# A change to a kernel

A Trainium2 kernel in raw Bass. Each change is traced through the code before it is run; then its result is given, and at the end why.

## The inputs

From the reference program:

~~~python
D_MODEL = 1024
BATCH = 1
SEQ = 512
DEPTH = 2
DEC_BATCH = 8
DEC_SEQ = 8
PAST_LEN = 1024
PAGE_SIZE = 128
D_A = D_MODEL // 2
CONV_W = 3
HD_B = 64
D_B = D_MODEL // 2
H_B = D_B // HD_B
R_W = 64
R_A = 64
R_G = 128
N_SHIFT = 3 * D_B + R_W + R_A + R_G
LNX_EPS = 64e-5
H_C = 4
DH_C = 64
Q_W = 2 * H_C * DH_C
K_W = 2 * H_C * DH_C
D_C = H_C * 2 * DH_C
SUBLN_EPS = 1e-5
Q_BLOCK = 128
N_IN = 3 * D_A + N_SHIFT + Q_W + K_W + D_C + 3 * D_MODEL
D_FF = 2816
NORM_EPS = 1e-6
kernel_name = 'hybrid_conv_rwkv7_diffattn_decoder_step'
~~~

The reference program's inputs, by name, type and shape:

~~~text
x_prompt: float32 [1, 512, 1024]
x_sample: float32 [8, 8, 1024]
cache_k: float32 [2, 80, 128, 8, 64]
cache_v: float32 [2, 80, 128, 4, 128]
state_wkv: float32 [2, 8, 8, 64, 64]
state_shift: float32 [2, 8, 1792]
state_conv: float32 [2, 8, 2, 512]
page_table: int32 [8, 8]
ffn1_norm: float32 [2, 1024]
ffn1_w_gate: float32 [2, 1024, 2816]
ffn1_w_up: float32 [2, 1024, 2816]
ffn1_w_down: float32 [2, 2816, 1024]
mix_norm: float32 [2, 1024]
w_in: float32 [2, 1024, 7936]
conv_w: float32 [2, 3, 512]
tm_mu: float32 [2, 1792]
w_up_w: float32 [2, 64, 512]
w0: float32 [2, 512]
a_up_w: float32 [2, 64, 512]
a0: float32 [2, 512]
g_up_w: float32 [2, 128, 512]
k_k: float32 [2, 512]
k_a: float32 [2, 512]
r_k: float32 [2, 8, 64]
lnx_w: float32 [2, 512]
lnx_b: float32 [2, 512]
lam_q1: float32 [2, 64]
lam_k1: float32 [2, 64]
lam_q2: float32 [2, 64]
lam_k2: float32 [2, 64]
subln_w: float32 [2, 128]
w_branch_a: float32 [2, 512, 1024]
w_branch_b: float32 [2, 512, 1024]
w_branch_c: float32 [2, 512, 1024]
w_out: float32 [2, 1024, 1024]
ffn2_norm: float32 [2, 1024]
ffn2_w_gate: float32 [2, 1024, 2816]
ffn2_w_up: float32 [2, 1024, 2816]
ffn2_w_down: float32 [2, 2816, 1024]
final_norm: float32 [1024]
~~~

## The kernel

This version passes the check below. Parts that the changes do not touch are left out, as marked.

~~~python
import math
from contextlib import ExitStack
import numpy as np
import concourse.bass as bass
from concourse import mybir
F32 = mybir.dt.float32
F32R = mybir.dt.float32r
I32 = mybir.dt.int32
ALU = mybir.AluOpType
ACT = mybir.ActivationFunctionType
AX = mybir.AxisListType
ds = bass.ds
P = 128
L = 2
D = 1024
KD = D // P
# ... lines 17 to 20 left out
TP, NB, TS = 512, 8, 8
NS = NB * TS
NT = TP + NS
NH = NT // 2
DB = 512
CB = DB // P
NSHIFT = 3 * DB + 256
CZ = NSHIFT // P
N_IN = 3 * DB + NSHIFT + 3 * DB + 3 * D
COL_Z = 3 * DB // P
COL_Q = COL_Z + CZ
COL_G = COL_Q + 3 * CB
PAST, PAGE = 1024, 128
NPG = PAST // PAGE
HC, MAPS = 4, 8
W = 64
# ... lines 37 to 42 stand in the diff
for _n, _c in (("ffn1_norm", KD), ("mix_norm", KD), ("ffn2_norm", KD), ("tm_mu", CZ), ("w0", CB), ("a0", CB),
               ("k_k", CB), ("k_a", CB), ("r_k", CB), ("lnx_w", CB), ("lnx_b", CB), ("conv_w", 3 * CB), ("subln_w", 1)):
    VEC[_n] = (_at, _c)
    _at += _c
NVEC = _at
def shape_constants():
    p = np.arange(P)
    half = p // W
# ... lines 51 to 65 left out
    new = np.full((P, NB, NS), NEG)
# ... lines 67 to 91 left out
class Steps:
    def __init__(self, sem, stage, book, new):
        self.sem, self.stage, self.book, self.new = sem, stage, book, new
# ... lines 95 to 105 left out
    def did(self, ins, name=None):
        ins.then_inc(self.sem, 1)
        self.n += 1
        if name is not None:
            assert self.new.get((self.stage, name), self.n) == self.n, (self.stage, name)
            self.new[(self.stage, name)] = self.n
    def own(self, eng):
        v = self.credit + self.n
        if self.it is not None:
            v = self.it * self.per + v
        elif v == 0:
            return
        eng.wait_ge(self.sem, v)
    def at(self, name):
        return self.credit + self.book.get((self.stage, name), 1)
    def wait(self, eng, name, it=0):
        v = self.credit + self.book.get((self.stage, name), 1)
        per = self.book.get((self.stage, "per"), 0)
        if not isinstance(it, int) or it:
            v = it * per + v
        eng.wait_ge(self.sem, v)
class Weights:
    def __init__(self, core, steps, given):
        self.core = core
        self.A, self.V, self.Q = steps
        self.given = given
        self.order, self.place_of = [], {}
        self.loads = []
# ... lines 134 to 137 left out
        self.next = {}
# ... lines 139 to 152 left out
        core = self.core
# ... lines 154 to 174 left out
    def low(self, dve):
# ... lines 176 to 180 left out
        hi, lo = (t[n % 3][:, 0:tile.shape[1], :] for t in (self.core.slot_hi, self.core.slot_lo))
        dve.wait_ge(self.A.sem, self.A.at(f"hi{key}"))
# ... lines 183 to 186 left out
class Sevens:
    def __init__(self, core, weights, steps, tag, before):
        self.core, self.weights, self.tag, self.before = core, weights, tag, before
        self.A, self.V, self.Q, self.G = steps
        self.at = {}
# ... lines 192 to 202 left out
        self.at[p] = (n11, n12, n21, n22, j22)
    def block(self, p, name):
        w, core = self.weights, self.core
# ... lines 206 to 234 left out
    def before_it(self, p):
        last = p - 2 if p == self.first + 1 else p - 1
        return last if last >= 0 else None
    def sums_t31(self, dve, p):
        core, V = self.core, self.V
# ... lines 240 to 249 left out
        core, V = self.core, self.V
# ... lines 251 to 259 left out
        for _ in range(2):
            self.weights.high(act)
    def vector_first(self, dve):
        for _ in range(2):
            self.weights.low(dve)
    def sum_t4(self, dve, p):
        core, V = self.core, self.V
# ... lines 267 to 270 left out
        core = self.core
# ... lines 272 to 276 left out
    def product(self, pe, p, name, left, out, start, ready=None):
        core = self.core
        pe.wait_ge(self.V.sem, self.V.at(f"lo{name}_{p}"))
        w_hi, w_lo = self.weights.pieces(f"{name}_{p}")
        operand = self.left(left)
        for c in range(4):
            if ready is not None:
                ready(c)
            hi, lo = operand(c)
# ... lines 286 to 301 left out
    def plain_pair(self, pe, p, given):
        core, V, tag = self.core, self.V, self.tag
        E, D = core.E[1], core.D[0]
        banks = ((E, "B11", 0), (D, "B12", 0), (E, "B21", 4), (D, "B22", 4))
        for n, (out, name, c0) in enumerate(banks):
# ... lines 307 to 311 left out
            w_hi, w_lo = self.weights.pieces(f"{name}_{p}")
# ... lines 313 to 322 left out
        V, tag = self.V, self.tag
# ... lines 324 to 343 left out
        core, tag, ahead = self.core, self.tag, lambda: self.weights.high(act)
# ... lines 345 to 362 left out
        core, V, tag, p = self.core, self.V, self.tag, self.first
        ahead = lambda: self.weights.low(dve)
        two = lambda t: t.rearrange("p (b t) -> p b t", b=2)
# ... lines 366 to 416 left out
    def __init__(self, core, l, which, weights, steps, first, tag, next_tag, before, next_vec, last=False, own_vec=None):
        super().__init__(core, weights, steps, tag, before)
        self.l, self.first, self.next_tag, self.next_vec, self.last = l, first, next_tag, next_vec, last
# ... lines 420 to 428 left out
        rows = lambda n: core.io[which + n].rearrange("l (c p) n -> p (l c) n", p=P)
# ... lines 430 to 447 left out
        self.after = f"ev{tag}1_{KD - 1}"
# ... lines 449 to 454 left out
        lo, hi = self.parts[b]
        key = self.down(h, j, b)
        V = self.V
# ... lines 458 to 465 left out
        w_hi, w_lo = self.weights.pieces(key)
# ... lines 467 to 476 left out
        core = self.core
# ... lines 478 to 500 left out
        core, ahead = self.core, lambda: self.weights.high(act)
# ... lines 502 to 544 left out
        core, c = self.core, ORDER[j]
# ... lines 546 to 562 left out
        core = self.core
# ... lines 564 to 568 left out
        core, V, ahead = self.core, self.V, lambda: self.weights.low(dve)
        r = core.rstd
        one, two = (slice(0, NH), slice(NH, NT))
# ... lines 572 to 634 left out
        core = self.core
# ... lines 636 to 646 left out
class Project(Sevens):
# ... lines 648 to 652 left out
        win = core.io["w_in"].rearrange("l (c p) n -> p (l c) n", p=P)[:, l * KD:(l + 1) * KD, :]
        tiles = [f + i for f, n in runs for i in range(n)]
        self.pairs = len(tiles) // 2
# ... lines 656 to 664 left out
        core, V = self.core, self.V
# ... lines 666 to 669 left out
        last = self.first + self.pairs - 1
# ... lines 671 to 702 left out
    def tile(self, p, s):
        return self.dest[:, 2 * (p - self.first) + s, :]
    def vector(self, dve, carried, follow):
        V, ahead = self.V, lambda: self.weights.low(dve)
        r = self.core.rstd
        one, two = (slice(0, NH), slice(NH, NT))
        def scale(p, s, t):
# ... lines 710 to 743 left out
class Merge:
    def __init__(self, core, l, y, y_hi, y_lo, m_hi, m_lo, tile, weights, steps, next_tag, next_vec):
        self.core, self.l, self.weights = core, l, weights
        self.y, self.y_hi, self.y_lo, self.m_hi, self.m_lo = y, y_hi, y_lo, m_hi, m_lo
        self.A, self.V, self.Q, self.G = steps
# ... lines 749 to 762 left out
        self.after = f"evm{KD - 2}"
        self.tag = "merge"
    def sync(self, sp):
        core, V = self.core, self.V
# ... lines 767 to 773 left out
    def products(self, pe, key, hi, lo, out, first, last, ready):
        pe.wait_ge(self.V.sem, self.V.at(f"lo{key}"))
        w_hi, w_lo = self.weights.pieces(key)
# ... lines 777 to 786 left out
        core, V = self.core, self.V
# ... lines 788 to 800 left out
        core, A, V = self.core, self.A, self.V
# ... lines 802 to 826 left out
        core, c = self.core, ORDER[j]
# ... lines 828 to 830 left out
    def gates_for(self, act, c):
        core = self.core
        rows = core.gates_d.rearrange("p (b c) t -> p b c t", b=3)
        act.dma_start(self.gates[c % 3][:], rows[:, :, c, :]).then_inc(core.gates_in[c % 3], 16)
    def scalar_first(self, act):
        for _ in range(2):
# ... lines 837 to 855 left out
    def vector(self, dve, carried, follow):
        core, A, V, Q = self.core, self.A, self.V, self.Q
        two = lambda t: t.rearrange("p (a t) -> p a t", a=2)
# ... lines 859 to 913 left out
class Core:
    def __init__(self, nc, ctx, io, book):
        self.nc, self.io, self.book, self.new = nc, io, book, {}
# ... lines 917 to 919 left out
        self.w_hi = sem("w_hi")
# ... lines 921 to 925 left out
        self.pe_steps, self.act_steps = sem("pe_steps"), sem("act_steps")
# ... lines 927 to 929 left out
        self.loads = [sem(f"loads{i}") for i in range(5)]
        self.stores = [sem(f"stores{i}") for i in range(2)]
        self.f_loaded = [sem("f_loaded0"), sem("f_loaded1")]
        self.f_hi, self.f_lo, self.f_done, self.f_out = sem("f_hi"), sem("f_lo"), sem("f_done"), sem("f_out")
        self.f_stored = [sem("f_stored0"), sem("f_stored1")]
# ... lines 935 to 944 left out
        at = BASE
# ... lines 946 to 950 left out
        self.ident = fixed("ident", [P, P])
        self.ones = fixed("ones", [P, P])
        self.halves = fixed("halves", [P, P])
# ... lines 954 to 956 left out
        self.eps = fixed("eps", [P, 4])
        self.pages = fixed("pages", [1, NB * NPG], I32)
        self.junk = fixed("junk", [P, 16])
        self.rstd = fixed("norm_rstd", [P, NT])
        assert at <= BASE + 5120
        at = BASE + 5120
        self.x_at = at
        self.x = fixed("x", [P, KD, NT])
        self.h_hi = fixed("h_hi", [P, KD, NT], F32R)
        self.h_lo = fixed("h_lo", [P, KD, NT], F32R)
# ... lines 967 to 972 left out
        half = 4 * 4 * P
# ... lines 974 to 982 left out
        self.s_hi = self.place("s_hi", [P, 4, 4, NH], self.s_at, F32R)
        self.s_lo = self.place("s_lo", [P, 4, 4, NH], self.s_at + s_bytes, F32R)
        self.s_raw = self.place("s_raw", [P, 4, 4, NH], self.s_at + s_bytes)
# ... lines 986 to 991 stand in the diff
    def place(self, name, shape, offset, dt=F32):
        return self.nc.alloc_sbuf_tensor_at(name, shape, dt, offset=offset)
    def region(self, prefix, at):
        here = [at]
        def tile(name, shape, dt=F32):
            t = self.place(f"{prefix}_{name}", shape, here[0], dt)
            here[0] += (4 * int(np.prod(shape[1:])) + 31) // 32 * 32
            assert here[0] <= LIMIT, (prefix, name, here[0])
            return t
        tile.at = here
        return tile
    def steps(self, sem, stage):
        return Steps(sem, stage, self.book, self.new)
# ... lines 1005 to 1017 left out
    def gate_tile(self, l, k):
        win = self.io["w_in"].rearrange("l (c p) n -> p (l c) n", p=P)
        return win[:, ds(l * KD, KD), (COL_G + k) * P:(COL_G + k + 1) * P]
    def split_hi(self, act, k, s, n=KD):
        act.wait_ge(self.w_loaded[s], 16 * k + 16)
        act.wait_ge(self.mm_done, 2 * k + s + 1)
        act.activation(self.whi[s][:, 0:n, :], self.raw[s][:, 0:n, :], ACT.Copy).then_inc(self.w_hi, 1)
    def split_lo(self, dve, k, s, n=KD):
        dve.wait_ge(self.w_hi, 2 * k + s + 1)
        dve.tensor_tensor(self.wlo[s][:, 0:n, :], self.raw[s][:, 0:n, :], self.whi[s][:, 0:n, :].bitcast(F32), ALU.subtract)\
           .then_inc(self.w_split, 1)
    def products(self, pe, k, s, hi, lo, out, bank_use=None, first=True, last=True, ready=None):
# ... lines 1030 to 1033 left out
        for c in range(chunks):
            if ready is not None:
                ready(c)
            w_hi, w_lo = self.whi[s][:, c, :], self.wlo[s][:, c, :]
# ... lines 1038 to 1044 left out
    def fill_load(self, sp, k, src):
        if k >= 2:
            sp.wait_ge(self.f_lo, k - 1)
        sp.dma_start(self.raw[k % 2][:], src).then_inc(self.f_loaded[k % 2], 16)
    def fill_hi(self, act, k):
        act.wait_ge(self.f_loaded[k % 2], 16 * (k // 2) + 16)
        if k >= 2:
            act.wait_ge(self.f_done, k - 1)
        act.activation(self.whi[k % 2][:], self.raw[k % 2][:], ACT.Copy).then_inc(self.f_hi, 1)
    def fill_lo(self, dve, k):
        dve.wait_ge(self.f_hi, k + 1)
        dve.tensor_tensor(self.wlo[k % 2][:], self.raw[k % 2][:], self.whi[k % 2][:].bitcast(F32), ALU.subtract)\
           .then_inc(self.f_lo, 1)
    def fill_products(self, pe, units):
        for k in range(units):
            pe.wait_ge(self.f_lo, k + 1)
            if k:
                pe.wait_ge(self.f_out, k)
            for c in range(KD):
                w_hi, w_lo = self.whi[k % 2][:, c, :], self.wlo[k % 2][:, c, :]
                for half in range(2):
# ... lines 1066 to 1070 left out
                    if c == KD - 1 and half == 1:
                        mm.then_inc(self.f_done, 1)
                    yield
    def fill_out(self, dve, k, stage):
        dve.wait_ge(self.f_done, k + 1)
        if k >= 2:
            dve.wait_ge(self.f_stored[k % 2], 16 * (k // 2))
        two = lambda t: t.rearrange("p (a t) -> p a t", a=2)
        dve.tensor_tensor(two(stage[k % 2][:]), self.D[1][:, :, 0:NH], two(self.rstd[:]), ALU.mult).then_inc(self.f_out, 1)
    def fill_store(self, sp, k, stage, dst, late=False):
        sp.wait_ge(self.f_out, k + 1)
        sp.dma_start(dst, stage[k % 2][:]).then_inc(self.late if late else self.f_stored[k % 2], 16)
    def fill_queue(self, sp, l, first, units, stage, late=False):
# ... lines 1084 to 1089 left out
        for i in range(2):
            sp.wait_ge(self.f_stored[i], 16 * ((units - late + 1 - i) // 2))
        yield
    @staticmethod
    def chase(eng, split, segments):
        k0 = 0
        for n, (pairs, unroll, finish, enter, *written) in enumerate(segments):
            last = n == len(segments) - 1
# ... lines 1098 to 1135 left out
    def tail_act(self, act, j, c, A, V, tag, vec, plain=False):
        one = lambda t: t[:, c, :]
        scale = vec[:, c:c + 1]
# ... lines 1139 to 1144 left out
    def tail_low(self, dve, c, A, V, tag, vec):
        one = lambda t: t[:, c, :]
        dve.wait_ge(A.sem, A.at(f"{tag}hi{c}"))
        V.did(dve.scalar_tensor_tensor(one(self.h_lo), one(self.x), vec[:, c:c + 1], one(self.h_hi).bitcast(F32),
                                       ALU.mult, ALU.subtract), f"{tag}lo{c}")
    def tail_acc(self, dve, j, A, V, tag):
        dve.wait_ge(A.sem, A.at(f"{tag}sq{j}"))
# ... lines 1152 to 1156 left out
        for half in range(2):
# ... lines 1158 to 1160 left out
    def stat_act(self, act, tag, A, Q):
        act.preload_act_table_set("sqrt_and_others")
        act.wait_ge(Q.sem, Q.at(f"{tag}stat"))
        A.did(act.activation(self.rstd[:].rearrange("p (a t) -> p a t", a=2), self.E[0][:, :, 0:NH], ACT.Sqrt,
                             bias=self.eps[:, 0:1], scale=1.0 / D), f"{tag}root")
# ... lines 1166 to 1201 left out
    def setup(self):
        nc, io, ev = self.nc, self.io, self.evac
        tile = self.region("setup", self.r0)
        rows = [tile(f"rows{l}", [P, P]) for l in range(L)]
# ... lines 1206 to 1209 left out
        A, V, Q, G = self.stage_steps("setup")
# ... lines 1211 to 1321 left out
                V.did(dve.tensor_tensor(lrow[:], lexp[:, L:2 * L], lexp[:, 0:L], ALU.subtract), "diff")
# ... lines 1323 to 1327 left out
    def stage_steps(self, stage, turns=False):
# ... lines 1329 to 1333 left out
    def early_pages(self):
        KB = 4 * NT
        at = [a for lo, hi in ((12, 24), (32, 36))
              for a in range(self.r0 + lo * KB, self.r0 + hi * KB - 4 * DB + 1, 4 * DB)]
        assert len(at) >= 2 * NPG
        return at
    def prompt_attention(self, l, proj, y, vtok, tile):
        nc, io = self.nc, self.io
        A, V, Q, G = self.stage_steps("prompt")
# ... lines 1343 to 1347 left out
        S = [tile(f"S{i}", [P, 2, TP]) for i in range(2)]
# ... lines 1349 to 1353 left out
        state = ring("state", [P, CB, NB * 2])
# ... lines 1355 to 1357 left out
        last = ring("last", [P, CB, 2 + NB * 2])
        rows_out = small("rows_out", [2 + NB * 2, DB])
        assert ring.at[0] <= self.x_at + 4 * KD * NT
        stage = [small(f"stage{i}", [P, NT]) for i in range(2)]
# ... lines 1362 to 1365 left out
        early = self.loads[2]
# ... lines 1367 to 1392 left out
        with nc.Block() as block:
            @block.sync
            def _(sp):
# ... lines 1396 to 1409 left out
                for k in range(fills):
# ... lines 1411 to 1419 left out
                    if k == fills - 3:
                        Gt.wait(sp, "conv1", HC // 2 - 1)
                        for t, pg in zip(first_keys, page):
                            sp.dma_start(t[:], ck[:, ds(l * pool_n + pg, 1), :].rearrange("t a n -> t (a n)")).then_inc(early, 16)
                next(queue)
                sp.wait_ge(early, 32 * NPG)
# ... lines 1426 to 1428 left out
            def _(pe):
# ... lines 1430 to 1443 left out
                A.wait(pe, "state")
# ... lines 1445 to 1485 left out
            def _(act):
                evac_kv(act, 0)
                Q.wait(act, "state")
# ... lines 1489 to 1491 left out
                for t in range(HC // 2):
                    At.loop(t)
                    def exp(u):
                        Vt.wait(act, f"negmax{u}", t)
                        At.own(act)
                        for m in range(2):
                            e = act.activation(S[u % 2][:, m, 0:keys(u)], S[u % 2][:, m, 0:keys(u)], ACT.Exp,
                                               bias=mx[u % 2][:, 2 + m:3 + m], scale=1.0, accum_out=ex[u % 2][:, m:m + 1])
                        At.did(e, f"exp{u}")
                    def out(u):
                        g, i = divmod(u, TP // P)
                        Qt.wait(act, f"pv{u}", t)
                        At.own(act)
                        At.did(act.activation(y[:, ds(t * 2 + (8 + g), 1), i * P:(i + 1) * P].rearrange("p a t -> p (a t)"),
                                              pv_bank, ACT.Copy), f"out{u}")
# ... lines 1507 to 1524 left out
            def _(dve):
# ... lines 1526 to 1528 left out
                dve.wait_ge(self.loads[0], 16)
                for t in range(HC // 2):
                    Vt.loop(t)
                    def maxima(u):
# ... lines 1533 to 1538 left out
                        bias = alibi[:, ds(t * 2 + g, 1), TP - n:TP].to_broadcast([P, 2, n])
# ... lines 1540 to 1568 left out
            def _(pool):
# ... lines 1570 to 1579 left out
                for h in range(HC):
# ... lines 1581 to 1592 left out
                    if h == 0:
                        A.wait(pool, "state")
# ... lines 1595 to 1624 left out
    def sample_attention(self, l, proj, y, vtok, tile):
        nc, io = self.nc, self.io
        A, V, Q, G = self.stage_steps("sample")
        KB, n_at = 4 * NT, HC * TS
        kt = tile("kt", [P, CB, PAST])
        past, new = tile("past", [P, PAST]), tile("new", [P, NB, NS])
        S = tile("S", [P, PAST + NS])
        qs = tile("qs", [P, CB, 32])
        comb = tile("comb", [P, 2, HC * TS])
        e0, e1 = tile("e0", [P, HC * TS]), tile("e1", [P, HC * TS])
        mx, ex = tile("mx", [P, 2]), tile("ex", [P, 2])
        at = tile("at", [P, (NPG + 1) * HC * TS])
        rows = tile("rows", [P, P])
        strip = lambda n: slice(32 * n, 32 * n + 32)
# ... lines 1639 to 1644 stand in the diff
        for a, b in ((self.r0 + 4 * KB, self.r0 + 8 * KB), (self.ring, self.r0)):
            places += range(a, b - 4 * DB + 1, 4 * DB)
        page = [self.place(f"page{i}", [P, DB], a) for i, a in enumerate(places[:4 * NPG])]
        kp, vp = ([page[(2 * w + s) * NPG:(2 * w + s + 1) * NPG] for s in range(2)] for w in range(2))
# ... lines 1649 to 1657 stand in the diff
                def page_loads(page, src, pages, loaded):
                    for j in range(NPG):
# ... lines 1660 to 1662 left out
                for b in range(NB):
                    if b == 1:
                        page[b] = self.page_numbers(sp, b, pool_n)
# ... lines 1666 to 1680 stand in the diff
                    pool.memset(self.junk[:, s:s + 1], 0.0).then_inc(kload[s], 16 * NPG)
                G.own(pool)
                G.did(pool.memset(qs[:], 0.0), "zero")
                for b in range(NB):
                    if b:
                        Q.wait(pool, f"scores{b - 1}")
                    for hf in range(2):
                        r = slice(64 * hf, 64 * hf + 64)
                        G.own(pool)
                        G.did(pool.tensor_copy(qs[r, :, hf * TS:hf * TS + TS],
# ... lines 1691 to 1696 stand in the diff
                    for n in range(2 * CB):
                        hf, c = divmod(n, CB)
# ... lines 1699 to 1701 left out
                            who(n + 6).wait(pe, f"kt{b - 1}_{n + 6}")
                        for j in range(4):
# ... lines 1704 to 1709 stand in the diff
                    A.wait(pe, f"kt{b}_7")
                    if b and head_at(b - 1) is not None:
                        A.wait(pe, f"log{head_at(b - 1)}")
                    for hf in range(2):
# ... lines 1714 to 1749 stand in the diff
                        for h in range(HC):
                            mm = pe.matmul(self.E[1][strip(h), 1, 0:P], at[0:m, j * n_at:(j + 1) * n_at],
                                           v[:, h * P:(h + 1) * P], start=(j == 0), stop=(j == NPG))
# ... lines 1753 to 1759 stand in the diff
                act.dma_start(past[:], io["alibi_past"]).then_inc(tables, 16)
                act.dma_start(new[:].rearrange("p b k -> p (b k)"), io["alibi_new"]).then_inc(tables, 16)
                act.dma_start(comb[:].rearrange("p b k -> p (b k)"), io["combine"]).then_inc(tables, 16)
                act.preload_act_table_set("natural_log_exp_and_others")
                def keys(b):
                    for n in range(1, 2 * CB, 2):
                        hf, c = divmod(n, CB)
# ... lines 1767 to 1769 left out
                        A.own(act)
                        A.did(act.activation(kt[:, c, hf * 512:(hf + 1) * 512], self.E[1][:, 0, :], ACT.Copy), f"kt{b}_{n}")
# ... lines 1772 to 1804 stand in the diff
                        h = head_at(b + 1)
                        A.did(act.activation(sq[:], y[:, 8 + h, 0:TP], ACT.Square), f"sq{h}")
                    Q.wait(act, f"pv{b}")
                    A.own(act)
                    A.did(act.activation(rows[:], self.E[1][:, 1, 0:P], ACT.Copy), f"rows{b}")
                out(NB - 1)
                A.own(act)
# ... lines 1812 to 1823 stand in the diff
                        Q.wait(dve, f"kturn{b}_{n}")
                        V.own(dve)
                        V.did(dve.tensor_copy(kt[:, c, hf * 512:(hf + 1) * 512], self.E[0][:, 0, :]), f"kt{b}_{n}")
                keys(0, (0, 2, 4, 6))
# ... lines 1828 to 1839 stand in the diff
                    V.own(dve)
                    V.did(dve.tensor_scalar(mx[:, 1:2], mx[:, 0:1], -1.0, None, ALU.mult), f"negmax{b}")
# ... lines 1842 to 1845 left out
                    V.did(dve.reciprocal(ex[:, 1:2], ex[:, 0:1]))
                    V.own(dve)
# ... lines 1848 to 1853 stand in the diff
                            dve.tensor_tensor(self.wlo[s][:], self.raw[s][:], self.whi[s][:].bitcast(F32), ALU.subtract)
                    h = head_at(b)
                    if h is not None:
                        yh = y[:, 8 + h, 0:TP]
                        A.wait(dve, f"rstd{h}")
                        V.did(dve.tensor_tensor(rstd[:], rstd[:], yh, ALU.mult))
# ... lines 1860 to 1865 stand in the diff
                V.own(dve)
                V.did(dve.tensor_scalar(ys, rstd_s[:], self.vec[:, sw:sw + 1], self.one_li[:], ALU.mult, ALU.mult))
    def project_shifted(self, l, z, last, tile):
        nc, io, ev = self.nc, self.io, self.evac
        A, V, Q, G = self.stage_steps("z")
# ... lines 1871 to 1877 stand in the diff
                self.credits(pool)
                self.given(pool, [(self.w_loaded[0], 16), (self.w_loaded[1], 16), (self.w_hi, 2), (self.w_split, 2)])
                pool.memset(self.junk[:, 15:16], 0.0).then_inc(self.pool_turns, 1)
            @block.sync
# ... lines 1882 to 1887 stand in the diff
                for s in range(2):
                    self.load_w(sp, pairs, s, self.gate_tile(l, FILL_PROMPT + s))
                for s in range(2):
                    sp.wait_ge(self.w_loaded[s], 16 * (pairs + 1))
            @block.tensor
            def _(pe):
                self.products(pe, 0, 0, self.h_hi, self.h_lo, self.D[0], (0, 1))
                pe.wait_ge(self.loads[0], 16)
# ... lines 1896 to 1904 left out
            def _(act):
                Q.wait(act, "state")
# ... lines 1907 to 1909 left out
            def _(dve):
                def shift(k, j, _, s):
                    c = k * 2 + s
                    zc = z[:, ds(c, 1), :].rearrange("p a t -> p (a t)")
# ... lines 1914 to 1916 left out
                    dve.tensor_tensor(z[:, ds(c, 1), :].rearrange("p a (b t) -> p (a b) t", b=2), self.D[s][:, :, 0:NH],
                                      self.rstd[:].rearrange("p (b t) -> p b t", b=2), ALU.mult).then_inc(ev[s], 1)
                    dve.wait_ge(ev[s], k + 2)
                    zs, dsm = (t[:, TP:NT].rearrange("p (b s) -> p b s", b=NB) for t in (zc, d))
# ... lines 1921 to 1924 left out
                    step(dve.tensor_tensor(d[:, 1:TP], zc[:, 0:TP - 1], zc[:, 1:TP], ALU.subtract))
                    step(dve.tensor_scalar(d[:, 0:1], zc[:, 0:1], -1.0, None, ALU.mult))
                    step(dve.tensor_tensor(dsm[:, :, 1:TS], zs[:, :, 0:TS - 1], zs[:, :, 1:TS], ALU.subtract))
                    step(dve.tensor_tensor(dsm[:, :, 0:1], state[:, ds(c, 1), :].rearrange("p a (b o) -> p (a b) o", o=1),
                                           zs[:, :, 0:1], ALU.subtract))
# ... lines 1930 to 1936 stand in the diff
        A, V, Q, G = self.stage_steps("rwkv")
        At, Vt, Qt, Gt = self.stage_steps("rwkv", True)
        E, D = self.E, self.D
# ... lines 1940 to 1953 left out
        sq = ring("sq", [P, NT])
# ... lines 1955 to 1960 left out
        S = [tile(f"S{i}", [P, W]) for i in range(2)]
        SP, Xs, Us, so, carried = (tile(n, [P, W]) for n in ("SP", "Xs", "Us", "so", "carried"))
        omka = tile("omka", [P, CB])
        stage = [tile(f"stage{i}", [P, NT]) for i in range(2)]
# ... lines 1965 to 1969 left out
        two = lambda t: t.rearrange("p (a t) -> p a t", a=2)
        win = lambda t, r=slice(0, P): t[r, :].rearrange("p (w s) -> p w s", w=NW)
# ... lines 1972 to 1984 left out
        with nc.Block() as block:
            @block.sync
            def _(sp):
# ... lines 1988 to 1996 left out
                sp.wait_ge(self.f_lo, fills)
                for s, n in enumerate("ab"):
                    rows = io[f"w_branch_{n}"].rearrange("l (c p) n -> p (l c) n", p=P)
                    sp.dma_start(self.raw_block[s][:], rows[:, ds(l * CB, CB), 0:P]).then_inc(self.w_loaded[s], 16)
# ... lines 2001 to 2006 left out
            def _(pe):
# ... lines 2008 to 2010 left out
                A.wait(pe, "rows")
# ... lines 2012 to 2159 left out
            def _(act):
# ... lines 2161 to 2163 left out
                Q.wait(act, "rows")
# ... lines 2165 to 2308 left out
                    Vt.did(dve.tensor_tensor(lw[:], cum[:], lw[:], ALU.subtract), "before")
# ... lines 2310 to 2452 left out
        nc, io = self.nc, self.io
        tile = self.region("final", self.r0)
        A, V, Q, G = self.stage_steps("final")
# ... lines 2456 to 2509 left out
    def build(self):
        nc = self.nc
        KB = 4 * NT
        y = self.place("y", [P, 12, NT], self.r0)
        proj = self.place("proj", [P, 24, NT], self.r0 + 12 * KB)
        z = self.place("z", [P, CZ, NT], self.r0 + 12 * KB)
        tile = self.region("last", self.r0 + 4 * KB)
        last, rows_out = tile("last", [P, CZ, 1 + NB]), tile("rows_out", [1 + NB, NSHIFT])
# ... lines 2518 to 2564 left out
    for _ in range(2):
        nc = make_nc()
        io = io_of(nc)
# ... lines 2568 to 2584 left out
def kernel(**inputs):
# ... lines 2586 to 2589 left out
    def io_of(nc):
        io = {n: nc.dram_tensor(f"in_{n}_dram", a.shape, mybir.dt.from_np(a.dtype), kind="ExternalInput").ap()
              for n, a in arrays.items()}
        io.update({n: nc.dram_tensor(f"out_{n}_dram", shape, F32, kind="ExternalOutput").ap() for n, shape in _OUTS})
# ... lines 2594 to 2597 left out
~~~

## The check

Each version is built for the chip and then run in the instruction-level simulator with its race detector on. The run must end, and the outputs must be finite and agree with the reference within bounds. A version can fail by a data race, a semaphore race, a deadlock, NaN or inf, wrong values, a read of memory that it has not written, or a refusal by the build. The simulator fills memory that was never written with NaN and refuses most reads of bytes that still belong to an earlier tile. The race detector takes semaphore waits and drains, with what follows from them, as order. Queue order serves between TensorE's matmuls and transposes, except in the row-tile case below; on another engine it does not order a compute instruction's write after an earlier compute instruction's read, whatever the distance. It also counts as data races, when nothing orders them, two engines on one PSUM bank and 32-partition quadrant, reads included; two matmuls from different row tiles of one tiling mode into one bank and quadrant; and two Pool instructions in which different Q7 cores both read or both write the same 16 partitions, the cores being counted from each operand's start partition. A wait on an engine's compute instruction covers its earlier compute instructions. Most reads of SBUF or PSUM bytes last written under another tensor's name are refused, padding included.

## Change 1, to the kernel above

~~~diff
--- before.py
+++ after.py
@@ -37,6 +37,8 @@
 NW = NT // W
 NEG = -1.0e30
 FILL_PROMPT = 12
+Z_EARLY = 4
+Z_LEFT = CZ - Z_EARLY
 BASE, LIMIT = 16512, 229344
 VEC = {}
 _at = 0
@@ -986,6 +988,7 @@
         self.temps = self.r0 + 22 * 4 * NT
         self.sq, self.acc = (self.place(n, [P, NT], LIMIT - (i + 1) * 4 * NT) for i, n in enumerate(("norm_sq", "norm_acc")))
         self.gates_d = nc.dram_tensor("gates_scratch", (P, 3 * KD, NT), F32).ap()
+        self.z_d = nc.dram_tensor("z_scratch", (P, Z_EARLY, NT), F32).ap()
         self.x_d = nc.dram_tensor("x_scratch", (P, KD, NT), F32).ap()
         self.D = [ctx.enter_context(nc.psum_tensor(f"dense{s}", [P, 2, 512], F32)) for s in range(2)]
         self.E = [ctx.enter_context(nc.psum_tensor(f"extra{s}", [P, 2, 512], F32)) for s in range(2)]
@@ -1639,6 +1642,14 @@
         norm = self.region("subnorm", self.x_at)
         sq, rstd = norm("sq", [P, TP]), norm("rstd", [P, TP])
         sq_s, rstd_s = norm("sq_s", [P, HC, NS]), norm("rstd_s", [P, HC, NS])
+        z_raw = [norm(f"z_raw{i}", [P, 4, P]) for i in range(2)]
+        z_hi, z_lo = ([norm(f"z_{n}{i}", [P, 4, P], F32R) for i in range(2)] for n in ("hi", "lo"))
+        assert norm.at[0] <= self.x_at + 4 * KD * NT
+        stage = [tile(f"z_stage{i}", [P, NT]) for i in range(2)]
+        halves = 2 * Z_EARLY
+        assert halves == NB
+        new_at, back_at = 448, 256
+        assert (NPG + 1) * HC * TS <= new_at
         sw = VEC["subln_w"][0]
         head_at = lambda b: b - 1 if 1 <= b <= HC else None
         places = self.early_pages()
@@ -1649,9 +1660,44 @@
         tables, kload, vload = self.loads[0], self.loads[1:3], self.loads[3:5]
         values = lambda b: vp[b % 2] if b < NB - 1 else kp[0]
         who = lambda n: (V, A)[n % 2]
+        def z_split(act, k):
+            act.wait_ge(self.f_loaded[k % 2], 16 * (k // 2) + 16)
+            if k >= 2:
+                act.wait_ge(self.f_done, k - 1)
+            act.activation(z_hi[k % 2][:], z_raw[k % 2][:], ACT.Copy).then_inc(self.f_hi, 1)
+        def z_rest(dve, k):
+            dve.wait_ge(self.f_hi, k + 1)
+            dve.tensor_tensor(z_lo[k % 2][:], z_raw[k % 2][:], z_hi[k % 2][:].bitcast(F32), ALU.subtract).then_inc(self.f_lo, 1)
+        def z_products(pe):
+            for k in range(halves):
+                u, hf = divmod(k, 2)
+                pe.wait_ge(self.f_lo, k + 1)
+                if u and hf == 0:
+                    pe.wait_ge(self.f_out, u)
+                for c in range(4):
+                    w_hi, w_lo, h = z_hi[k % 2][:, c, :], z_lo[k % 2][:, c, :], 4 * hf + c
+                    for half in range(2):
+                        t, o = slice(half * NH, (half + 1) * NH), self.D[1][:, half, 0:NH]
+                        pe.matmul(o, w_hi, self.h_hi[:, h, t], start=(h == 0), stop=False)
+                        pe.matmul(o, w_hi, self.h_lo[:, h, t], start=False, stop=False)
+                        mm = pe.matmul(o, w_lo, self.h_hi[:, h, t], start=False, stop=(h == KD - 1))
+                        if c == 3 and half == 1:
+                            mm.then_inc(self.f_done, 1)
+                        yield
         with nc.Block() as block:
             @block.sync
             def _(sp):
+                win = io["w_in"].rearrange("l (c p) n -> p (l c) n", p=P)
+                def z_load(k):
+                    u, hf = divmod(k, 2)
+                    if k >= 2:
+                        sp.wait_ge(self.f_lo, k - 1)
+                    sp.dma_start(z_raw[k % 2][:], win[:, ds(l * KD + 4 * hf, 4), (COL_Z + Z_LEFT + u) * P:(COL_Z + Z_LEFT + u + 1) * P])\
+                      .then_inc(self.f_loaded[k % 2], 16)
+                def z_store(u):
+                    sp.wait_ge(self.f_out, u + 1)
+                    sp.dma_start(self.z_d[:, u, :], stage[u % 2][:]).then_inc(self.f_stored[u % 2], 16)
+                z_load(0)
                 ck = io["cache_k"].rearrange("l g t m d -> t (l g) (m d)")
                 cv = io["cache_v"].rearrange("l g t m d -> t (l g) (m d)")
                 pool_n = io["cache_k"].shape[1]
@@ -1666,15 +1712,21 @@
                     elif b >= 2:
                         Q.wait(sp, f"pv{b - 2}")
                     page_loads(page[b], cv, values(b), vload[b % 2])
+                    if b + 1 < halves:
+                        z_load(b + 1)
                     if b + 2 < NB:
                         page[b + 2] = self.page_numbers(sp, b + 2, pool_n)
                         Q.wait(sp, f"kturn{b}_7")
                         page_loads(page[b + 2], ck, kp[b % 2], kload[b % 2])
+                    if b >= 2 and b % 2 == 0:
+                        z_store(b // 2 - 1)
                 Q.wait(sp, f"pv{NB - 2}")
-                win = io["w_in"].rearrange("l (c p) n -> p (l c) n", p=P)
                 for s in range(2):
                     sp.dma_start(self.raw[s][:], win[:, ds(l * KD, KD), (COL_Z + s) * P:(COL_Z + s + 1) * P])\
                       .then_inc(self.w_loaded[s], 16)
+                z_store(Z_EARLY - 1)
+                for i in range(2):
+                    sp.wait_ge(self.f_stored[i], 16 * (Z_EARLY // 2))
             @block.gpsimd
             def _(pool):
                 for s in range(2):
@@ -1691,6 +1743,7 @@
                                                proj[r, 12:16, TP + b * TS:TP + (b + 1) * TS]), f"q{b}" if hf else None)
             @block.tensor
             def _(pe):
+                z_part = z_products(pe)
                 def turn_keys(b):
                     s = b % 2
                     pe.wait_ge(kload[s], 16 * NPG * (b // 2 + 1))
@@ -1704,6 +1757,8 @@
                             tr = pe.transpose(self.E[n % 2][:, 0, j * P:(j + 1) * P],
                                               kp[s][hf * 4 + j][:, c * P:(c + 1) * P], self.ident[:])
                         Q.did(tr, f"kturn{b}_{n}")
+                        if b:
+                            next(z_part)
                 def scores(b):
                     G.wait(pe, f"q{b}")
                     V.wait(pe, f"kt{b}_6")
@@ -1714,36 +1769,43 @@
                         for c in range(CB):
                             pe.matmul(self.D[0][strip(c), hf, :], qs[:, c, :], kt[:, c, hf * 512:(hf + 1) * 512],
                                       start=True, stop=True)
+                def new_scores(b):
                     for c in range(CB):
-                        mm = pe.matmul(self.D[1][strip(c), 0, 0:NS], qs[:, c, :], proj[:, 16 + c, TP:NT],
+                        mm = pe.matmul(self.E[0][strip(c), 1, new_at:new_at + NS], qs[:, c, :], proj[:, 16 + c, TP:NT],
                                        start=True, stop=True)
                     Q.did(mm, f"scores{b}")
                 def back(b):
                     A.wait(pe, f"rows{b}")
                     if b:
                         A.wait(pe, f"out{b - 1}")
-                    Q.did(pe.transpose(self.D[1][:, 1, 0:P], rows[:], self.ident[:]), f"back{b}")
+                    Q.did(pe.transpose(self.E[1][:, 1, back_at:back_at + P], rows[:], self.ident[:]), f"back{b}")
                 turn_keys(0)
                 scores(0)
+                new_scores(0)
                 for b in range(NB):
                     if b + 1 < NB:
                         turn_keys(b + 1)
+                    if b:
+                        back(b - 1)
                     V.wait(pe, f"weights{b}")
                     h = head_at(b)
                     if h is not None:
                         A.wait(pe, f"sq{h}")
-                        Q.did(pe.matmul(self.D[1][:, 0, :], self.ones[:], sq[:], start=True, stop=True), f"sum{h}")
+                        Q.did(pe.matmul(self.D[0][:, 0, :], self.ones[:], sq[:], start=True, stop=True), f"sum{h}")
                     for j in range(NPG + 1):
                         m = P if j < NPG else NS
                         mm = pe.matmul(self.E[0][0:m, 1, j * n_at:(j + 1) * n_at], S[:, j * P:j * P + m], e1[:],
                                        start=True, stop=True)
                     Q.did(mm, f"turn{b}")
-                    if b:
-                        back(b - 1)
                     if b + 1 < NB:
                         scores(b + 1)
+                    else:
+                        for _ in range(2 * 4):
+                            next(z_part)
                     pe.wait_ge(vload[b % 2], 16 * NPG * (b // 2 + 1))
                     A.wait(pe, f"turned{b}")
+                    if b + 1 < NB:
+                        new_scores(b + 1)
                     for j in range(NPG + 1):
                         m = P if j < NPG else NS
                         v = values(b)[j][:] if j < NPG else vtok[0:NS, TP // P, :]
@@ -1753,7 +1815,7 @@
                     Q.did(mm, f"pv{b}")
                 back(NB - 1)
                 A.wait(pe, "sq_s")
-                Q.did(pe.matmul(self.D[1][:, 0, 0:HC * NS], self.ones[:], sq_s[:].rearrange("p h t -> p (h t)"),
+                Q.did(pe.matmul(self.D[0][:, 0, 0:HC * NS], self.ones[:], sq_s[:].rearrange("p h t -> p (h t)"),
                                 start=True, stop=True), "sum_s")
             @block.scalar
             def _(act):
@@ -1772,33 +1834,35 @@
                 def out(b):
                     Q.wait(act, f"back{b}")
                     A.own(act)
-                    own = self.D[1][:, 1, 0:HC * (n_at + TS)].rearrange("p (h x) -> p h x", h=HC)[:, :, 0:TS]
+                    own = self.E[1][:, 1, back_at:back_at + HC * (n_at + TS)].rearrange("p (h x) -> p h x", h=HC)[:, :, 0:TS]
                     A.did(act.activation(y[:, 8:12, TP + b * TS:TP + (b + 1) * TS], own, ACT.Copy), f"out{b}")
                 keys(0)
+                z_split(act, 0)
                 for b in range(NB):
                     V.wait(act, f"negmax{b}")
                     A.own(act)
                     A.did(act.activation(S[:], S[:], ACT.Exp, bias=mx[:, 1:2], scale=1.0, accum_out=ex[:, 0:1]), f"exp{b}")
                     if b + 1 < NB:
                         keys(b + 1)
+                        z_split(act, b + 1)
                     else:
                         for s in range(2):
                             act.wait_ge(self.w_loaded[s], 16)
                             act.activation(self.whi[s][:], self.raw[s][:], ACT.Copy).then_inc(self.w_hi, 1)
+                    if b:
+                        out(b - 1)
                     h = head_at(b)
                     if h is not None:
                         Q.wait(act, f"sum{h}")
                         if h:
                             V.wait(act, f"scaled_y{h - 1}")
                         A.own(act)
-                        A.did(act.activation(rstd[:], self.D[1][:, 0, :], ACT.Ln, bias=self.eps[:, 1:2], scale=1.0 / P), f"log{h}")
+                        A.did(act.activation(rstd[:], self.D[0][:, 0, :], ACT.Ln, bias=self.eps[:, 1:2], scale=1.0 / P), f"log{h}")
                     Q.wait(act, f"turn{b}")
                     act.activation(at[:, 0:NPG * n_at], self.E[0][:, 1, 0:NPG * n_at], ACT.Copy)
                     A.own(act)
                     A.did(act.activation(at[0:NS, NPG * n_at:], self.E[0][0:NS, 1, NPG * n_at:(NPG + 1) * n_at], ACT.Copy),
                           f"turned{b}")
-                    if b:
-                        out(b - 1)
                     if h is not None:
                         A.did(act.activation(rstd[:], rstd[:], ACT.Exp, scale=-0.5), f"rstd{h}")
                     if head_at(b + 1) is not None:
@@ -1812,12 +1876,19 @@
                 A.did(act.activation(sq_s[:], y[:, 8:12, TP:NT], ACT.Square), "sq_s")
                 Q.wait(act, "sum_s")
                 A.own(act)
-                A.did(act.activation(rstd_s[:].rearrange("p h t -> p (h t)"), self.D[1][:, 0, 0:HC * NS], ACT.Ln,
+                A.did(act.activation(rstd_s[:].rearrange("p h t -> p (h t)"), self.D[0][:, 0, 0:HC * NS], ACT.Ln,
                                      bias=self.eps[:, 1:2], scale=1.0 / P))
                 A.own(act)
                 A.did(act.activation(rstd_s[:], rstd_s[:], ACT.Exp, scale=-0.5), "rstd_s")
             @block.vector
             def _(dve):
+                two = lambda t: t.rearrange("p (a t) -> p a t", a=2)
+                def z_out(u):
+                    dve.wait_ge(self.f_done, 2 * u + 2)
+                    if u >= 2:
+                        dve.wait_ge(self.f_stored[u % 2], 16 * (u // 2))
+                    dve.tensor_tensor(two(stage[u % 2][:]), self.D[1][:, :, 0:NH], two(self.rstd[:]), ALU.mult)\
+                       .then_inc(self.f_out, 1)
                 def keys(b, ns):
                     for n in ns:
                         hf, c = divmod(n, CB)
@@ -1828,12 +1899,13 @@
                 dve.wait_ge(tables, 48)
                 V.own(dve)
                 V.did(dve.scalar_tensor_tensor(e0[:], comb[:, 1, :], self.nlam[:], comb[:, 0, :], ALU.mult, ALU.add))
+                z_rest(dve, 0)
                 for b in range(NB):
                     Q.wait(dve, f"scores{b}")
                     dve.scalar_tensor_tensor(S[:, 0:PAST].rearrange("p (a k) -> p a k", a=2), self.D[0][:], 0.125,
                                              past[:].rearrange("p (a k) -> p a k", a=2), ALU.mult, ALU.add)
                     V.own(dve)
-                    V.did(dve.scalar_tensor_tensor(S[:, PAST:], self.D[1][:, 0, 0:NS], 0.125, new[:, b, :],
+                    V.did(dve.scalar_tensor_tensor(S[:, PAST:], self.E[0][:, 1, new_at:new_at + NS], 0.125, new[:, b, :],
                                                    ALU.mult, ALU.add), f"scaled{b}")
                     V.own(dve)
                     V.did(dve.tensor_reduce(mx[:, 0:1], S[:], AX.X, ALU.max))
@@ -1848,6 +1920,9 @@
                     V.did(dve.tensor_scalar(e1[:], e0[:], ex[:, 1:2], None, ALU.mult), f"weights{b}")
                     if b + 1 < NB:
                         keys(b + 1, (4, 6))
+                        z_rest(dve, b + 1)
+                        if b % 2:
+                            z_out(b // 2)
                     else:
                         for s in range(2):
                             dve.wait_ge(self.w_hi, s + 1)
@@ -1860,6 +1935,7 @@
                         V.own(dve)
                         V.did(dve.tensor_scalar(yh, rstd[:], self.vec[:, sw:sw + 1], self.one_li[:], ALU.mult, ALU.mult),
                               f"scaled_y{h}")
+                z_out(Z_EARLY - 1)
                 ys = y[:, 8:12, TP:NT]
                 A.wait(dve, "rstd_s")
                 V.did(dve.tensor_tensor(rstd_s[:], rstd_s[:], ys, ALU.mult))
@@ -1871,7 +1947,7 @@
         rows_in, state = tile("rows_in", [NB, NSHIFT]), tile("state", [P, CZ, NB])
         diff = [tile(f"diff{i}", [P, NT]) for i in range(2)]
         win = io["w_in"].rearrange("l (c p) n -> p (l c) n", p=P)
-        pairs, mu0 = CZ // 2, VEC["tm_mu"][0]
+        pairs, mu0 = Z_LEFT // 2, VEC["tm_mu"][0]
         with nc.Block() as block:
             @block.gpsimd
             def _(pool):
@@ -1882,6 +1958,7 @@
             def _(sp):
                 sp.dma_start(rows_in[:], io["state_shift"].rearrange("l b n -> (l b) n")[ds(l * NB, NB), :])\
                   .then_inc(self.loads[0], 16)
+                sp.dma_start(z[:, Z_LEFT:CZ, :], self.z_d).then_inc(self.loads[1], 16)
                 with sp.Fori(0, pairs - 1) as k:
                     for s in range(2):
                         self.load_w(sp, k + 1, s, win[:, ds(l * KD, KD), ds((k * 2 + (COL_Z + 2 + s)) * P, P)])
@@ -1930,7 +2007,26 @@
                     dve.wait_ge(self.dve_turns, done(6))
                     dve.scalar_tensor_tensor(zc, d[:], self.vec[:, ds(c + mu0, 1)], zc, ALU.mult, ALU.add)\
                        .then_inc(self.pool_turns, 1)
+                def shift_early(i):
+                    c, d = Z_LEFT + i, diff[i % 2]
+                    zc = z[:, c, :]
+                    zs, dsm = (t[:, TP:NT].rearrange("p (b s) -> p b s", b=NB) for t in (zc, d))
+                    if i >= 2:
+                        V.wait(dve, f"early{i - 2}")
+                    V.did(dve.tensor_copy(last[:, c, 0:1], zc[:, TP - 1:TP]))
+                    V.did(dve.tensor_copy(last[:, c, 1:], zc[:, TP + TS - 1:NT:TS]))
+                    V.did(dve.tensor_tensor(d[:, 1:TP], zc[:, 0:TP - 1], zc[:, 1:TP], ALU.subtract))
+                    V.did(dve.tensor_scalar(d[:, 0:1], zc[:, 0:1], -1.0, None, ALU.mult))
+                    V.did(dve.tensor_tensor(dsm[:, :, 1:TS], zs[:, :, 0:TS - 1], zs[:, :, 1:TS], ALU.subtract))
+                    V.did(dve.tensor_tensor(dsm[:, :, 0:1], state[:, c, :].rearrange("p (b o) -> p b o", o=1),
+                                            zs[:, :, 0:1], ALU.subtract))
+                    V.own(dve)
+                    V.did(dve.scalar_tensor_tensor(zc, d[:], self.vec[:, c + mu0:c + mu0 + 1], zc, ALU.mult, ALU.add), f"early{i}")
+                dve.wait_ge(self.loads[1], 16)
                 A.wait(dve, "state")
+                for i in range(Z_EARLY):
+                    shift_early(i)
+                V.own(dve)
                 self.chase(dve, lambda k, s: self.split_lo(dve, k, s), [(pairs, 1, shift, None)])
     def recurrence(self, l, z, y, y_hi, y_lo, last, rows_out, tile):
         nc, io = self.nc, self.io
~~~

### Trace

1. Inventory, in diff order.
- Constants: `Z_EARLY = 4`, so `Z_LEFT` = 14 - 4 = 10.
- New DRAM `z_d`, shape (P, 4, NT).
- Sample stage: `z_raw/z_hi/z_lo` in the x region, two `z_stage` tiles, column offsets 448 and 256.
- New helpers using `f_loaded, f_hi, f_lo, f_done, f_out, f_stored` and both banks of `D[1]`.
- Sync: `z_load` and `z_store` woven into the page loop.
- Tensor: new scores move to `E[0]` half 1, `back` to `E[1]` half 1, sums to `D[0]` half 0; `back(b-1)` moves up; `new_scores` is separated.
- Scalar: `z_split`; `out(b-1)` moves before `log`.
- Vector: `z_rest`, `z_out`.
- Shifted projection: `pairs` 7 to 5, a load on `loads[1]`, and `shift_early`.

2. Does the x region hold the new tiles? `sq` and `rstd` take 2048 each, `sq_s` and `rstd_s` 1024 each: 6144. Six [P,4,128] tiles of 2048 make 12288. The sum 18432 equals 4·8·576, and the assertion is `<=`. It holds exactly.

3. Other space. The listed sample tiles sum to 16384+4096+2048+4352+512+256+256+64+1152+512 = 29632; the stages add 4608, giving 34240. The region's start is not printed, so the total against LIMIT cannot be formed.

4. Are the generator's steps counted right? Each half yields 4·2 = 8 times. `turn_keys(0)` gives none; `turn_keys(1)` through `turn_keys(7)` give eight each, finishing halves 0 through 6; the last branch gives eight for half 7. `f_done` ends at 8, which `z_out(3)` needs.

5. Do the z waits form a cycle?
- Half 0 needs `f_lo` 1. `z_rest(0)` precedes the vector loop and needs `z_split(0)`, placed before the scalar loop after `keys(0)`; its load is first on sync.
- Half 1 runs in `turn_keys(2)`, tensor trip 1, and needs `f_lo` 2 from vector trip 0. That needs `f_hi` 2 from scalar trip 0. These need only `turn_keys(1)` and earlier scores.
- Half 2 runs in tensor trip 2 and needs `f_out` 1. `z_out(0)` is in vector trip 1 and needs `f_done` 2, complete after `turn_keys(2)`.
- Halves 4 and 6 need `f_out` 2 and 3, from vector trips 3 and 5, needing `f_done` 4 and 6 from `turn_keys(4)` and `turn_keys(6)`.
- Half 7 needs `f_lo` 8 from vector trip 6.
Each wait points backward.

6. Sync. In trip b, `z_load(b+1)` waits `f_lo` b, produced in vector trip b-2 or earlier. `z_store(0)` in trip 2 waits `f_out` 1; stores 1 and 2 are in trips 4 and 6, store 3 follows. `z_out(2)` needs `f_stored[0]` 16 from trip 2, and `z_out(3)` needs `f_stored[1]` 16 from trip 4. Final waits are 32 on each semaphore, two stores each. Next page loads sit behind stores whose producers lie in vector trip b-1, which do not need those pages. No cycle appears.

7. Buffer reuse. Could `z_lo[0]` be overwritten by `z_rest(2)` under half 0? `z_rest` waits `f_hi` 3, and `z_split(2)` first waits `f_done` 1, so half 0 is finished. `z_raw` reload waits `f_lo` k-1, which follows the scalar read through `f_hi`. No two DMAs in flight share an `f_loaded` semaphore.

8. `D[1]`. Its users are only z matmuls and `z_out`; `f_done` and `f_out` alternate them. The first matmul of each half-bank has `start=(h == 0)`; hf=1 continues with False. Interleaved transposes target other banks, so the bits stay set. Output 288 columns fits 512.

9. `E[0]` half 1. Turned weights occupy columns 0 to 287, new scores 448 to 511. `new_scores(b+1)` follows `A.wait(pe, f"turned{b}")`, closing the scalar read. Vector reads after `scores{b+1}`. Turn matmuls of the next trip wait `weights{b+1}`, after that read. Clearing bits matters to no open group. Thus neither data nor bank sharing collides.

10. `E[1]` half 1. `back(b-1)` waits `rows{b-1}`, so the pv result has been read. Would pv of trip b collide with the scalar read in `out(b-1)`? Scalar now does `out(b-1)` before `turned{b}`, and tensor waits `turned{b}` before pv. The moved line is what orders it. The read's last used column is 256+127, inside the 128 transposed; its slice end 416 is inside the bank.

11. `D[0]` half 0. `sum{h}` follows `weights{b}`, after the vector read of scores. `scores(b+1)` waits `log{head_at(b)}` before writing. Scalar reaches that log through `out(b-1)`, whose `back(b-1)` is now issued before `weights{b}`: no cycle. Had `back` stayed after the scores, this would hang. The final `sum_s` comes after the scaled read of trip 7.

12. S and qs. The name `scores{b}` is signalled after `new_scores`, so Pool's rewrite of `qs` and Vector's rewrite of `S` wait for all readers, including the turn matmuls.

13. Shifted projection. Five pairs fill tiles 0 to 9; the DMA fills 10 to 13 under name `z`, and vector waits `loads[1]` 16. Source columns `COL_Z + 10 + u` match. Sample ended only after all four stores were confirmed. `rstd` scaling uses `self.rstd`, not the local tile.

14. `shift_early`. Diff writes are disjoint: 1..511, 0, samples. `V.own` precedes the combining instruction, covering reads of `zc`. Trips 2 and 3 wait `early0` and `early1` before reusing a diff tile, and the final `V.own` protects the chase. `last[:, c, 1:]` gets positions 519 to 575 step 8, eight elements. `state` is waited for.

15. Are the `f_` semaphores zero at sample start? Prompt and recurrence both count them from zero, and the z stage regrants `w_loaded` 16 through `given`, which suggests a clear at stage ends. The clearing lines are left out. Likewise the place of prompt's `small` tiles and the use of `late` are left out; no fault is shown.

16. Weighing. No fault follows from the printed lines. The riskiest new access is pv writing `E[1]` half 1 beside `out(b-1)`, closed by `A.wait(pe, f"turned{b}")` with the moved `out`. Remaining risk is space and unseen stage boundaries. The forecast is that it passes.

Verdict before the run: it passes the check (chance of passing: 77 in 100).

### Result

The version passed the check. It also gave the right result on a Trainium2 chip.

## Why change 1 passed

A near version failed with a data race:

~~~text
PsumBankConflict: PSUM bank conflict (core 0): Activation READ(extra0) and the earlier PE WRITE(extra0) both use PSUM bank 5, partitions 0-31, and nothing orders them: the earlier instruction is PE instruction #4837 and engine Activation is only synchronized with PE instructions through #4828.
Prior Instruction I-11513 :  PE Matmult out=[dt.float32@extra0_set+928:[[1024, 32], [1, 64]]] in=[dt.float32@proj_88_set+9728:[[13824, 128], [1, 64]], dt.float32@sample_qs_10288_set:[[128, 128], [1, 32]]] start_tensor_calc=True stop_tensor_calc=True tile_size=(128, 32) tile_position=(0, 0) 
[cut]
~~~

From that version to this one:

~~~diff
--- before.py
+++ after.py
@@ -1649,6 +1649,6 @@
         halves = 2 * Z_EARLY
         assert halves == NB
-        new_at, back_at = 416, 288
-        assert (NPG + 1) * HC * TS <= back_at
+        new_at, back_at = 448, 256
+        assert (NPG + 1) * HC * TS <= new_at
         sw = VEC["subln_w"][0]
         head_at = lambda b: b - 1 if 1 <= b <= HC else None
@@ -1770,4 +1770,5 @@
                             pe.matmul(self.D[0][strip(c), hf, :], qs[:, c, :], kt[:, c, hf * 512:(hf + 1) * 512],
                                       start=True, stop=True)
+                def new_scores(b):
                     for c in range(CB):
                         mm = pe.matmul(self.E[0][strip(c), 1, new_at:new_at + NS], qs[:, c, :], proj[:, 16 + c, TP:NT],
@@ -1778,10 +1779,13 @@
                     if b:
                         A.wait(pe, f"out{b - 1}")
-                    Q.did(pe.transpose(self.E[0][:, 1, back_at:back_at + P], rows[:], self.ident[:]), f"back{b}")
+                    Q.did(pe.transpose(self.E[1][:, 1, back_at:back_at + P], rows[:], self.ident[:]), f"back{b}")
                 turn_keys(0)
                 scores(0)
+                new_scores(0)
                 for b in range(NB):
                     if b + 1 < NB:
                         turn_keys(b + 1)
+                    if b:
+                        back(b - 1)
                     V.wait(pe, f"weights{b}")
                     h = head_at(b)
@@ -1794,6 +1798,4 @@
                                        start=True, stop=True)
                     Q.did(mm, f"turn{b}")
-                    if b:
-                        back(b - 1)
                     if b + 1 < NB:
                         scores(b + 1)
@@ -1803,4 +1805,6 @@
                     pe.wait_ge(vload[b % 2], 16 * NPG * (b // 2 + 1))
                     A.wait(pe, f"turned{b}")
+                    if b + 1 < NB:
+                        new_scores(b + 1)
                     for j in range(NPG + 1):
                         m = P if j < NPG else NS
@@ -1831,5 +1835,5 @@
                     Q.wait(act, f"back{b}")
                     A.own(act)
-                    own = self.E[0][:, 1, back_at:back_at + HC * (n_at + TS)].rearrange("p (h x) -> p h x", h=HC)[:, :, 0:TS]
+                    own = self.E[1][:, 1, back_at:back_at + HC * (n_at + TS)].rearrange("p (h x) -> p h x", h=HC)[:, :, 0:TS]
                     A.did(act.activation(y[:, 8:12, TP + b * TS:TP + (b + 1) * TS], own, ACT.Copy), f"out{b}")
                 keys(0)
@@ -1846,4 +1850,6 @@
                             act.wait_ge(self.w_loaded[s], 16)
                             act.activation(self.whi[s][:], self.raw[s][:], ACT.Copy).then_inc(self.w_hi, 1)
+                    if b:
+                        out(b - 1)
                     h = head_at(b)
                     if h is not None:
@@ -1858,6 +1864,4 @@
                     A.did(act.activation(at[0:NS, NPG * n_at:], self.E[0][0:NS, 1, NPG * n_at:(NPG + 1) * n_at], ACT.Copy),
                           f"turned{b}")
-                    if b:
-                        out(b - 1)
                     if h is not None:
                         A.did(act.activation(rstd[:], rstd[:], ACT.Exp, scale=-0.5), f"rstd{h}")
~~~

The easiest place to break is `E[0]` half 1. It holds the turned weights (columns 0 to 287) and the new scores (448 to 511), which use different columns of one bank. Disjoint columns do not help: the Trainium skill's PSUM page says two engines must be ordered per bank and 32-partition quadrant.

In this version Tensor runs `A.wait(pe, f"turned{b}")` and only then `new_scores(b + 1)`, so Scalar's copies into `at` are finished. The vector read of the new scores is covered by `scores{b}` on one side and `weights{b}` on the other.

In the near version these matmuls were still inside `scores(b + 1)`, before the `turned{b}` wait. The message names such a write: offset 928 is 512 + 416, its `new_at`, with 64 columns at tile position (0, 0). Scalar was synchronized only through PE #4828, before the write, #4837. The Scalar read is not named. It is likely a `turned` copy or `out(b - 1)`, both of which read `E[0]` half 1 there.

This version also moves `back` and `out` to `E[1]` half 1. There `out(b - 1)` precedes `turned{b}` on Scalar, and Tensor waits for `turned{b}` before the pv matmuls, so that bank is ordered too.

The trace in hindsight. The forecast was right. Step 9 decided it: it closed the bank of the near version's message with the `turned{b}` wait, and step 10 closed the new use of `E[1]`.

Step 11 is false in "Had back stayed after the scores, this would hang". In the version before the change, `back(b-1)` stood after `turn{b}` and before `scores(b + 1)`. Left there, it would still precede the wait for the log, and the printed lines show no cycle (not run). Only a `back(b-1)` placed after `scores(b + 1)` would close one, since `scores(b + 1)` waits for a log that Scalar reaches only after `out(b - 1)`.

Step 15 rested on left-out lines and a guess about semaphore clearing, and step 3 could not form its total. The pass settles both doubts for this version. The other counts hold, among them 18432, 34240, 64 generator steps and the columns 256 to 383.

To carry over. When a result moves into a PSUM bank that another engine still reads, check that the new write comes after a wait covering every such read in that bank and quadrant, even where the columns are disjoint.
